# A change to a kernel

A Trainium2 kernel in Tile. Each change is traced through the code before it is run; then its result is given, and at the end why.

## The inputs

From the reference program:

~~~python
D_MODEL = 1024
BATCH = 1
SEQ = 256
DEPTH = 2
HEAD_DIM = 64
GDN_WIDTH = 3 * D_MODEL // 8
CONV_WIDTH = D_MODEL // 4
FOX_WIDTH = D_MODEL - GDN_WIDTH - CONV_WIDTH
MIX_WIDTH = GDN_WIDTH + CONV_WIDTH + FOX_WIDTH
GDN_HEADS = GDN_WIDTH // HEAD_DIM
FOX_HEADS = FOX_WIDTH // HEAD_DIM
GDN_SHORT_CONV = 4
GDN_CHUNK = 64
CONV_KERNEL = 31
FOX_BLOCK = 128
FFN_DENSE = ((8 * D_MODEL // 3 + 127) // 128) * 128
N_EXPERTS = 8
TOP_K = 2
FFN_EXPERT = 7 * D_MODEL // 2
MOE_BLOCK = 128
N_DENSE = (DEPTH + 1) // 2
N_MOE = DEPTH // 2
DEEPNORM_ALPHA = (2 * DEPTH) ** 0.25
DEEPNORM_BETA = (8 * DEPTH) ** -0.25
LN_EPS = 1e-5
NORM_EPS = 1e-6
IN_SIZES = (GDN_WIDTH, GDN_WIDTH, GDN_WIDTH, GDN_HEADS, GDN_HEADS, GDN_WIDTH,
            2 * CONV_WIDTH,
            FOX_WIDTH, FOX_WIDTH, FOX_WIDTH, FOX_HEADS)
IN_COLS = sum(IN_SIZES)
kernel_name = 'hybrid_gdn_conformer_fox_moe_deepnorm'
~~~

The reference program's inputs, by name, type and shape:

~~~text
x: float32 [1, 256, 1024]
w_in: float32 [2, 1024, 3218]
mix_scale: float32 [2, 1024]
w_out: float32 [2, 1024, 1024]
gdn_conv_w: float32 [2, 4, 1152]
gdn_a_log: float32 [2, 6]
gdn_dt_bias: float32 [2, 6]
gdn_norm_w: float32 [2, 64]
cnv_dw_w: float32 [2, 31, 256]
cnv_dw_b: float32 [2, 256]
cnv_ln_g: float32 [2, 256]
cnv_ln_b: float32 [2, 256]
fox_f_bias: float32 [2, 6]
ln_mix_g: float32 [2, 1024]
ln_mix_b: float32 [2, 1024]
ln_ffn_g: float32 [2, 1024]
ln_ffn_b: float32 [2, 1024]
ffn_w1: float32 [1, 1024, 2816]
ffn_w3: float32 [1, 1024, 2816]
ffn_w2: float32 [1, 2816, 1024]
moe_router: float32 [1, 1024, 8]
moe_w1: float32 [1, 8, 1024, 3584]
moe_w3: float32 [1, 8, 1024, 3584]
moe_w2: float32 [1, 8, 3584, 1024]
~~~

## The kernel

This version passes the check below. Parts that the changes do not touch are left out, as marked.

~~~python
from contextlib import ExitStack, nullcontext
import concourse.bass as bass
import concourse.tile as tile
from concourse import mybir
from concourse._compat import with_exitstack
F32 = mybir.dt.float32
F32R = mybir.dt.float32r
I32 = mybir.dt.int32
AF = mybir.ActivationFunctionType
OP = mybir.AluOpType
AX = mybir.AxisListType
PSUM = bass.MemoryType.PSUM
D = 1024
SEQ = 256
# ... lines 15 to 22 left out
FFN_EXPERT = 3584
NE = 8
# ... lines 25 to 31 left out
@with_exitstack
def tile_hybrid_decoder(ctx: ExitStack, tc: tile.TileContext, x_in, w_in, mix_scale, w_out, gdn_conv_w,
                        gdn_a_log, gdn_dt_bias, gdn_norm_w, cnv_dw_w, cnv_dw_b, cnv_ln_g, cnv_ln_b,
                        fox_f_bias, ln_mix_g, ln_mix_b, ln_ffn_g, ln_ffn_b, ffn_w1, ffn_w3, ffn_w2,
                        moe_router, moe_w1, moe_w3, moe_w2, out):
    nc = tc.nc
    V, S, G, T = nc.vector, nc.scalar, nc.gpsimd, nc.tensor
# ... lines 39 to 45 stand in the diff
        stack = ctx.enter_context(ExitStack())
        wp["more"] = stack.enter_context(tc.tile_pool(name=name, bufs=1, side="right", reuse_waits="tile"))
        wp["stack"] = stack
    def fewer_weights():
        wp["stack"].close()
        wp["more"] = None
    iot = mcst.tile([128, 128], F32, name="iot")
    G.iota(iot, pattern=[[1, 128]], base=0, channel_multiplier=-1, allow_small_or_imprecise_dtypes=True)
    ident = cst.tile([128, 128], F32, name="ident")
    V.tensor_scalar(ident, iot, 0.0, None, op0=OP.is_equal)
    upper = mcst.tile([128, 128], F32, name="upper")
    V.tensor_scalar(upper, iot, 0.0, None, op0=OP.is_ge)
    supper = cst.tile([128, 128], F32R, name="supper")
    V.tensor_scalar(supper, iot, 0.0, None, op0=OP.is_gt)
# ... lines 60 to 77 left out
    V.tensor_scalar(up64, jp, 0.0, None, op0=OP.is_ge)
    V.tensor_scalar(id64, jp, 0.0, None, op0=OP.is_equal)
    V.tensor_scalar(msk_dt, up64, 2.0 * BIG, -BIG, op0=OP.mult, op1=OP.add)
    ci = tmp.tile([128, 64], I32, name="ci")
    ri = tmp.tile([128, 64], I32, name="ri")
    G.iota(ci, pattern=[[1, 64]], base=0, channel_multiplier=0)
    G.iota(ri, pattern=[[0, 64]], base=0, channel_multiplier=1)
    V.tensor_scalar(ri, ri, 63, None, op0=OP.bitwise_and)
    V.tensor_tensor(ri, ri, ci, op=OP.bitwise_xor)
# ... lines 87 to 89 left out
    V.tensor_scalar(xlo_, jp, 0.0, None, op0=OP.is_lt)
    V.tensor_mul(xlo_, xlo_, xr)
    lvl = []
    for k in range(6):
# ... lines 94 to 96 left out
        lvl.append(m)
    lvl0t = mcst.tile([128, 64], F32, name="lvl0t")
    V.tensor_scalar(lvl0t, jp, 0.0, None, op0=OP.is_gt)
    V.tensor_mul(lvl0t, lvl0t, xr)
    V.tensor_scalar(lvl0t, lvl0t, 1.0, None, op0=OP.is_equal)
    tmp_stack.close()
# ... lines 103 to 108 left out
    xt = cst.tile([128, NB, D], F32, name="xt")
    for b in range(NB):
        nc.sync.dma_start(xt[:, b, :], x_in[0, b * 128:(b + 1) * 128, :])
    par, small = [], []
    for l in range(2):
        pt = mcst.tile([128, 128], F32, name=f"par{l}")
        sm = mcst.tile([128, 18], F32, name=f"small{l}")
        par.append(pt)
        small.append(sm)
    rt = cst.tile([128, 8, NE], F32, name="rt")
    def load_params(l, q_small):
        q = nc.gpsimd
        rows = mcst.tile([R_ROWS, 128], F32, name="rows", tag="rows", bufs=1)
        for i, t in enumerate((gdn_a_log, gdn_dt_bias, fox_f_bias)):
            q_small.dma_start(small[l][:, 6 * i:6 * i + 6],
                              bass.AP(tensor=t.tensor, offset=t.offset + l * H, ap=[[0, 128], [1, H]]))
        q.dma_start(rows[R_C4:R_C31], gdn_conv_w[l].rearrange("k (i c) -> (k i) c", c=128))
        q.dma_start(rows[R_C31:R_CB], cnv_dw_w[l].rearrange("k (i c) -> (k i) c", c=128))
        q.dma_start(rows[R_CB:R_LG], cnv_dw_b[l].rearrange("(i c) -> i c", c=128))
        q.dma_start(rows[R_LG:R_LB], cnv_ln_g[l].rearrange("(i c) -> i c", c=128))
        q.dma_start(rows[R_LB:R_MS], cnv_ln_b[l].rearrange("(i c) -> i c", c=128))
        q.dma_start(rows[R_MS:R_NW], mix_scale[l].rearrange("(i c) -> i c", c=128))
        for s in range(2):
            q.dma_start(rows[R_NW:R_ROWS, 64 * s:64 * s + 64], gdn_norm_w[l].rearrange("(o c) -> o c", o=1))
        return rows
    def turn_params(l, rows, p):
        T.transpose(p[:, :R_ROWS], rows, ident[:R_ROWS, :R_ROWS])
# ... lines 136 to 140 left out
    def bcast_row(dst, src_row):
        nc.gpsimd.dma_start(dst, bass.AP(tensor=src_row.tensor, offset=src_row.offset, ap=[[0, 128], [1, D]]))
    rows_ = [load_params(0, nc.sync), None]
    def split(src, hi, lo):
        S.activation(hi, src, AF.Copy)
        return V.tensor_sub(lo, src, hi.bitcast(F32))
    def stage(src, a, b, which=None, into=None):
        if which is None:
            which = ("base", "more")[wp["n"] % 2] if wp["more"] else "base"
            wp["n"] += 1
        t = into
        if t is None:
            t = wp[which].tile([128, 2048], F32, name="w", tag="w", bufs=WB[0])
        t = t[:, :a * b].rearrange("p (a b) -> p a b", a=a)
# ... lines 155 to 160 stand in the diff
        for name, n in (("whi", WB[1]), ("wlo", WB[2])):
            if wp["small"] and m <= 1024:
                t = wp["small"].tile([128, 1024], F32R, name=name, tag=name, bufs=1)
            else:
                t = wp[which].tile([128, 2048], F32R, name=name, tag=name, bufs=n)
            r.append(t[:, :m].rearrange("p (a b) -> p a b", a=w.shape[1]))
        d = 2 if w.shape[1] == 2 else 1
        h = w.shape[d] // 2
# ... lines 169 to 174 stand in the diff
    def mm3(o, terms, first, last, wide):
        n = len(terms)
        for i, (a, b) in enumerate(terms):
            T.matmul(o, a[0], b[0], start=first and i == 0, stop=False)
            if wide:
                T.matmul(o, a[1], b[0], start=False, stop=False)
            else:
                T.matmul(o, a[0], b[1], start=False, stop=False)
        for i, (a, b) in enumerate(terms):
            if wide:
                m = T.matmul(o, a[0], b[1], start=False, stop=last and i == n - 1)
            else:
                m = T.matmul(o, a[1], b[0], start=False, stop=last and i == n - 1)
        return m
    def rsqrt_small(dst, src, n, eps, scale, pool):
        m = V.tensor_scalar(dst, src, scale, eps, op0=OP.mult, op1=OP.add)
        G.tensor_tensor(dst, dst, mhalf[:, :n], op=OP.pow)
# ... lines 192 to 195 left out
    xhl = [cst.tile([128, 8, SEQ], F32R, name=n) for n in ("xth", "xtl")]
    def transpose_x(b, mk):
        for g in range(2):
            p = mk()
            for j in range(4):
                k = 4 * g + j
                T.transpose(p[:, j * 128:(j + 1) * 128], xt[:, b, k * 128:(k + 1) * 128], ident)
            pv = p.rearrange("p (j t) -> p j t", j=4)
            hi = xhl[0][:, 4 * g:4 * g + 4, b * 128:(b + 1) * 128]
            lo = xhl[1][:, 4 * g:4 * g + 4, b * 128:(b + 1) * 128]
            S.activation(hi, pv, AF.Copy)
            marks["x"] = V.tensor_sub(lo, pv, hi.bitcast(F32))
    def layer_norm_block(b, y, gam, bet, lp):
        xb = xt[:, b, :]
        r = lp.tile([128, D], F32, name="lnr", tag="lnr", bufs=2) if y else xb
        for h, yy in enumerate(y or ()):
            V.scalar_tensor_tensor(r[:, 512 * h:512 * h + 512], xb[:, 512 * h:512 * h + 512], ALPHA, yy,
                                   op0=OP.mult, op1=OP.add)
# ... lines 214 to 220 left out
        for h in range(2):
            c = slice(512 * h, 512 * h + 512)
            V.scalar_tensor_tensor(r[:, c], r[:, c], mv[:, 0:1], gam[:, c], op0=OP.subtract, op1=OP.mult)
            last = V.scalar_tensor_tensor(xb[:, c], r[:, c], rs, bet[:, c], op0=OP.mult, op1=OP.add)
        return last
    def mixer(l):
        W = w_in[l].rearrange("(j p) c -> p j c", p=128)
        P = par[l]
        if wp["more"]:
            fewer_weights()
        with ExitStack() as es:
# ... lines 232 to 235 left out
            wp["small"] = gp
            def columns(c0, n):
                return load(W[:, :, c0:c0 + n], 8, n)
# ... lines 239 to 248 left out
            def put_mixed(i, t, src, f):
                hi, lo = mix[0][:, i, t], mix[1][:, i, t]
# ... lines 251 to 381 left out
            def normed(cvs, name, factor, mul=None):
# ... lines 383 to 385 left out
                for i in range(3):
                    hs = slice(2 * i, 2 * i + 2)
# ... lines 388 to 396 left out
                for i in range(3):
                    hs = slice(2 * i, 2 * i + 2)
# ... lines 399 to 421 left out
            def in_chunk(b, left, name):
                p = g1(), g1()
                for h in range(H):
                    hp, i = h % 2, h // 2
                    hs = slice(64 * hp, 64 * hp + 64)
# ... lines 427 to 564 left out
            def fox_heads(tiles):
                for i in tiles:
# ... lines 567 to 572 left out
                    for hp in range(2):
                        h = 2 * i + hp
                        hs = slice(64 * hp, 64 * hp + 64)
                        nb = gp.tile([128, 384], F32, name="nb", tag="nb", bufs=3)
# ... lines 577 to 593 left out
                        pt = f1()
# ... lines 595 to 609 left out
            def recurrence():
# ... lines 611 to 631 left out
                for b in range(NB):
# ... lines 633 to 635 left out
                    for c in range(2):
# ... lines 637 to 640 left out
                        else:
                            pve, pvo = g1(), g1()
                            for h in range(H):
                                hp, i = h % 2, h // 2
                                hs = slice(64 * hp, 64 * hp + 64)
# ... lines 646 to 651 left out
                            for h in range(H):
                                hp, i = h % 2, h // 2
                                hs = slice(64 * hp, 64 * hp + 64)
# ... lines 655 to 724 left out
            done = None
            def out_proj(k, b):
# ... lines 727 to 729 left out
                hi, lo = wo[k]
                for hf in range(2):
                    cc = slice(512 * hf, 512 * hf + 512)
# ... lines 733 to 743 left out
            with after("norm"):
# ... lines 745 to 749 left out
                if l == 1:
                    with after("xT"):
                        for b in range(NB):
                            split(xt[:, b, :], xh[:, b, :], xl[:, b, :])
    xh, xl = [t.rearrange("p a b -> p (a b)").rearrange("p (b d) -> p b d", b=NB) for t in xhl]
    logits = cst.tile([128, NB, NE], F32, name="logits")
    def route(b, mk, lp):
        xT = lp.tile([128, 8, 128], F32, name="xT", tag="xT", bufs=2)
        for g in range(2):
            p = mk()
            for j in range(4):
                k = 4 * g + j
                T.transpose(p[:, 128 * j:128 * j + 128], xt[:, b, 128 * k:128 * k + 128], ident)
            pv = p.rearrange("p (j t) -> p j t", j=4)
            marks["xT"] = S.activation(xT[:, 4 * g:4 * g + 4, :], pv, AF.Copy)
        p = mk()
        for j in range(8):
            T.matmul(p[:, :NE], xT[:, j, :], rt[:, j, :], start=(j == 0), stop=(j == 7))
        V.tensor_copy(logits[:, b, :], p[:, :NE])
    def dense_ffn(l):
# ... lines 770 to 773 left out
        with ExitStack() as es:
            gp = es.enter_context(tc.tile_pool(name="ffn", bufs=1, reuse_waits="tile"))
            ps = es.enter_context(tc.tile_pool(name="fps", bufs=1, space=PSUM, reuse_waits="tile"))
            gam = gp.tile([128, D], F32, name="gam")
            bta = gp.tile([128, D], F32, name="bta")
            bcast_row(gam, ln_ffn_g[l])
            bcast_row(bta, ln_ffn_b[l])
            py = [[ps.tile([128, 512], F32, name="py", tag="py", bufs=4) for hf in range(2)] for b in range(NB)]
            nf = FFN_DENSE // 128
            def down(w2, hs, g, bs=range(NB)):
                for b in bs:
                    t = slice(b * 128, b * 128 + 128)
                    for hf in range(2):
                        cc = slice(512 * hf, 512 * hf + 512)
                        mm3(py[b][hf], [((hh[:, t], hl[:, t]), (w2[0][:, a, cc], w2[1][:, a, cc]))
                                        for a, (hh, hl) in enumerate(hs)], g == 0, g == nf // 2 - 1, True)
            pend = None
            for g in range(nf // 2):
                with after("x") if g == 1 else nullcontext():
                    w1, w3 = [load(w[:, :, 256 * g:256 * g + 256], 8, 256, None if g else "more") for w in (W1, W3)]
                hs = []
                for a in range(2):
                    ph = ps.tile([128, 2, SEQ], F32, name="ph", tag="ph", bufs=4)
                    for m, w in ((0, w1), (1, w3)):
                        mm3(ph[:, m, :], [((w[0][:, j, a * 128:a * 128 + 128], w[1][:, j, a * 128:a * 128 + 128]),
                                           (xhl[0][:, j, :], xhl[1][:, j, :])) for j in range(8)], True, True, False)
                    h = gp.tile([128, SEQ], F32, name="h", tag="h", bufs=3)
                    S.activation(h, ph[:, 0, :], AF.Silu)
                    V.tensor_mul(h, h, ph[:, 1, :])
                    hh = gp.tile([128, SEQ], F32R, name="hh", tag="hh", bufs=5)
                    hl = gp.tile([128, SEQ], F32R, name="hl", tag="hl", bufs=5)
                    split(h, hh, hl)
                    hs.append((hh, hl))
                if pend and g < nf // 2 - 1:
                    down(*pend)
                    pend = None
                with after("x") if g == 0 else nullcontext():
                    w2 = load(W2[:, 2 * g:2 * g + 2, :], 2, D)
                last, pend = pend, (w2, hs, g)
            n = None
            for b in range(NB):
                for pd in (last, pend):
                    down(*pd, [b])
                with tc.issue_after(n.ins) if n else nullcontext():
                    n = layer_norm_block(b, py[b], gam, bta, gp)
            marks["norm"] = n
            with after("norm"):
                for b in range(NB):
# ... lines 822 to 827 stand in the diff
            def t1():
                return ps.tile([128, 512], F32, name="t1", tag="t1", bufs=2)
            experts = {0: 0}
            order_i = gp.tile([128, 2 * NE + 1], I32, name="order_i")
            class Job:
                def __init__(self, k, n, base=0):
                    self.k, self.n, self.base = k, n, base
                    self.x = None
                def rows(self, w):
                    if self.k not in experts:
                        experts[self.k] = nc.values_load(
                            order_i[0:1, self.k:self.k + 1], engines=[mybir.EngineType.SP], min_val=0, max_val=NE - 1,
                            skip_runtime_bounds_check_because="a rank of 8 experts")
                    e = experts[self.k]
                    w = w[li, e:e + 1] if isinstance(e, int) else w[li, bass.ds(e, 1)]
                    return w.rearrange("o (j p) f -> p (o j) f", p=128)
                def ys(self):
                    return [ps.tile([128, 512], F32, name="py", tag="py", bufs=6) for hf in range(2)]
            NF = FFN_EXPERT // 512
            def first_pieces(jb, w, f):
                w = jb.rows(w)
                return [(w[:, j:j + 4, 512 * f:512 * f + 512], 4, 512) for j in (0, 4)]
# ... lines 850 to 856 stand in the diff
            spare = [spare[0][:, :2048], spare[0][:, 2048:], gp.tile([128, 2048], F32, name="spare", tag="xg", bufs=2)]
            early = [stage(*s, which=("more", "base")[i // 2]) for i, s in enumerate(piece_list[:4])]
            early[:2] = [parts(s) for s in early[:2]]
            early += [stage(*s) for s in piece_list[4:10]]
            early += [stage(*s, into=t) for s, t in zip(piece_list[10:], spare)]
            def fetch(*src):
                nonlocal early
                if not early:
                    return load(*src)
                w = early.pop(0)
                return w if isinstance(w, list) else parts(w)
            sel = gp.tile([128, NB, NE], F32R, name="sel")
            gate = gp.tile([128, NB, NE], F32, name="gate")
            later = gp.tile([128, NE, NE], F32, name="later")
            G.iota(later, pattern=[[1, NE], [-1, NE]], base=0, channel_multiplier=0,
                   allow_small_or_imprecise_dtypes=True)
# ... lines 873 to 880 stand in the diff
                other = v[:, :, None, :].to_broadcast(sh)
                own = v[:, :, :, None].to_broadcast(sh)
                gt = gp.tile(sh, F32, name="gt", tag="gt", bufs=1)
                eq = gp.tile(sh, F32, name="eq", tag="eq", bufs=1)
                V.tensor_tensor(gt, other, own, op=OP.is_gt)
                V.tensor_tensor(eq, other, own, op=OP.is_equal)
                V.tensor_mul(eq, eq, later[:, None].to_broadcast(sh))
                V.tensor_add(gt, gt, eq)
                V.tensor_reduce(dst, gt, axis=AX.X, op=OP.add)
            rank = gp.tile([128, NB, NE], F32, name="rank")
            ranks(rank, logits, NB)
            V.tensor_scalar(sel, rank, 2.0, None, op0=OP.is_lt)
            p = t1()
            own = sel.rearrange("p b e -> p (b e)")
            T.matmul(p[:, 0:2 * NE], supper, own, start=True, stop=False)
            T.matmul(p[:, NE:2 * NE], ones_r, sel[:, 0, :], start=False, stop=True)
            T.matmul(p[:, 2 * NE:4 * NE], ones_r, own, start=True, stop=True)
            pos = gp.tile([128, NB, NE], F32, name="pos")
            V.scalar_tensor_tensor(pos, p[:, :2 * NE].rearrange("p (b e) -> p b e", b=NB), 1.0, sel.bitcast(F32),
                                   op0=OP.add, op1=OP.mult)
# ... lines 901 to 909 stand in the diff
            def chore(n=1):
                while chores and n:
                    n -= 1
                    if next(chores[0][1], "end") == "end":
                        chores.pop(0)
            def finish(jb):
                while any(jb is c[0] for c in chores):
                    chore()
            def bank(tag):
# ... lines 919 to 935 stand in the diff
                        for b in range(NB):
                            for src in (xh, xl):
                                T.matmul(p[:w], oh[:, b, :w], src[:, b, 512 * hf:512 * hf + 512],
                                         start=(b == 0 and src is xh), stop=(b == NB - 1 and src is xl))
                        S.activation(xs[hf][:w], p[:w], AF.Copy)
                        yield
                    for hf in range(2):
# ... lines 943 to 949 stand in the diff
                    pt = bank(tag)
                    for b in range(NB):
                        T.transpose(pt[:, 128 * b:128 * b + 128], oh[:, b, :].bitcast(F32), ident)
                    ohT = gp.tile([128, NB, 128], F32R, name="ohT", tag="ohT", bufs=5)
                    V.tensor_copy(ohT, pt[:, :256].rearrange("p (b t) -> p b t", b=NB))
                    jb.ohT.append(ohT)
                    yield
            def scatter(jb, tag):
                def halves(hf):
                    r = []
                    for y in jb.y:
                        t = gp.tile([128, 2, 512], F32R, name="yT", tag="hT", bufs=4)
                        split(y[hf], t[:, 0], t[:, 1])
                        r.append(t)
                    return r
                def spread(b, hf, ys):
                    cc = slice(512 * hf, 512 * hf + 512)
                    p = bank(tag)
                    for i, (ohT, y) in enumerate(zip(jb.ohT, ys)):
                        T.matmul(p, ohT[:, b, :], y[:, 0], start=(i == 0), stop=False)
                        T.matmul(p, ohT[:, b, :], y[:, 1], start=False, stop=(i == len(ys) - 1))
                    V.scalar_tensor_tensor(xt[:, b, cc], p, gatej[:, b, jb.k:jb.k + 1], xt[:, b, cc],
                                           op0=OP.mult, op1=OP.add)
                if len(jb.y) == 1:
                    ys = [halves(0), halves(1)]
                    yield
                    for b in range(NB):
                        for hf in range(2):
                            spread(b, hf, ys[hf])
                            yield
                else:
                    for hf in range(2):
                        ys = halves(hf)
                        yield
                        for b in range(NB):
# ... lines 985 to 991 stand in the diff
                    T.matmul(o, flat(a), b[0], start=first and i == 0, stop=False)
                for a, b in terms:
                    T.matmul(o[:64], a[:, 0, :], b[1], start=False, stop=False)
                a, b = terms[-1]
                T.matmul(o, flat(a), b[0], start=first and n == 1, stop=last)
            def first(jb, w, f):
                p = bank("t1")
                for j, src in zip((0, 4), first_pieces(jb, w, f)):
                    hi, lo = fetch(*src)
                    mm3(p, [((jb.x[:, j + q, 0, :], jb.x[:, j + q, 1, :]), (hi[:, q, :], lo[:, q, :]))
                            for q in range(4)], j == 0, j == 4, True)
                return p
            def second(jb, hT, f):
                if f == 0:
                    jb.y = [jb.ys()]
                for q, src in zip((0, 2), second_pieces(jb, f)):
                    hi, lo = fetch(*src)
                    for hf in range(2):
                        cc = slice(512 * hf, 512 * hf + 512)
                        mm3(jb.y[0][hf], [((hT[:, 0, q + k, :], hT[:, 1, q + k, :]), (hi[:, k, cc], lo[:, k, cc]))
                                          for k in range(2)], f == 0 and q == 0, f == NF - 1 and q == 2, True)
            def one_by_one(jobs, then=()):
                pend = None
                for jb, nxt in zip(jobs, [[j] for j in jobs[1:]] + [list(then)]):
                    if jb.x is None:
                        chores.append((jb, gather(jb, "py")))
                    for f in range(NF):
                        if f == 0:
                            finish(jb)
                        p1 = first(jb, moe_w1, f)
                        chore()
                        p3 = first(jb, moe_w3, f)
                        h = gp.tile([128, 512], F32, name="h", tag="h", bufs=2)
                        S.activation(h, p1, AF.Silu)
                        V.tensor_mul(h, h, p3)
                        chore()
                        if pend:
                            second(*pend)
                            if f == 0:
                                chores.append((pend[0], scatter(pend[0], "py")))
                                chore()
                        pt = bank("t1")
                        for q in range(4):
                            T.transpose(pt[:, 128 * q:128 * q + 128], h[:, 128 * q:128 * q + 128], ident)
                        hT = gp.tile([128, 1024], F32R, name="hT", tag="hT", bufs=4)
                        hT = hT.rearrange("p (s q t) -> p s q t", q=4, s=2)
                        split(pt.rearrange("p (q t) -> p q t", q=4), hT[:, 0], hT[:, 1])
                        pend = (jb, hT, f)
                        if f == NF - 4:
# ... lines 1041 to 1130 stand in the diff
            with tc.issue_after(marks["gathered"].ins):
                early[2:4] = [parts(s) for s in early[2:4]]
            mx = gp.tile([128, NB, 2], F32, name="mx")
            V.tensor_reduce(mx[:, :, 0:1], logits, axis=AX.X, op=OP.max)
            V.tensor_sub(gate, logits, mx[:, :, 0:1].to_broadcast([128, NB, NE]))
            S.activation(gate, gate, AF.Exp)
            V.tensor_mul(gate, gate, sel.bitcast(F32))
            V.tensor_reduce(mx[:, :, 1:2], gate, axis=AX.X, op=OP.add)
            V.reciprocal(mx[:, :, 1:2], mx[:, :, 1:2])
            V.tensor_mul(gate, gate, mx[:, :, 1:2].to_broadcast([128, NB, NE]))
            with after("xT"):
                for b in range(NB):
                    S.activation(xt[:, b, :], xt[:, b, :], AF.Copy, scale=ALPHA)
            key = gp.tile([128, 1, NE], F32, name="key")
            V.tensor_copy(key[:, 0, :], cnt)
            V.memset(key[:, :, 0:1], 1.0e6)
            erank = gp.tile([128, 1, NE], F32, name="erank")
            ranks(erank, key, 1)
            job = gp.tile(sq, F32, name="job")
            V.tensor_tensor(job, erank.to_broadcast(sq), e_idx[:, :, None].to_broadcast(sq),
                            op=OP.is_equal)
            by = gp.tile(sq, F32, name="by")
            def by_job(dst, v):
                V.tensor_mul(by, job, v[:, None, :].to_broadcast(sq))
                V.tensor_reduce(dst, by, axis=AX.X, op=OP.add)
            order = gp.tile([128, 2 * NE + 1], F32, name="order")
            by_job(order[:, 0:NE], e_idx)
            for b in range(NB):
# ... lines 1159 to 1170 stand in the diff
            gam, bta = norm[:, :D], norm[:, D:2 * D]
# ... lines 1172 to 1178 stand in the diff
            n = None
            for b in range(NB):
                with tc.issue_after(n.ins) if n else nullcontext():
                    n = layer_norm_block(b, None, gam, bta, gp)
                for h in range(2):
                    c = slice(512 * h, 512 * h + 512)
                    nc.sync.dma_start(out[0, b * 128:(b + 1) * 128, c], xt[:, b, c])
# ... lines 1186 to 1190 left out
    mixers.close()
    moe(1)
_INS = ['x', 'w_in', 'mix_scale', 'w_out', 'gdn_conv_w', 'gdn_a_log', 'gdn_dt_bias', 'gdn_norm_w', 'cnv_dw_w',
        'cnv_dw_b', 'cnv_ln_g', 'cnv_ln_b', 'fox_f_bias', 'ln_mix_g', 'ln_mix_b', 'ln_ffn_g', 'ln_ffn_b',
        'ffn_w1', 'ffn_w3', 'ffn_w2', 'moe_router', 'moe_w1', 'moe_w3', 'moe_w2']
_OUTS = [((1, 256, 1024), 'float32')]
def kernel(**inputs):
# ... lines 1198 to 1200 left out
    from concourse import mybir as _mybir
    from concourse.bass_utils import run_bass_kernel_spmd as _run
    nc = _bacc.Bacc("TRN2", target_bir_lowering=False, num_devices=1)
    arrays, args = {}, []
    for name in _INS:
        a = _np.ascontiguousarray(inputs[name])
        arrays[f"in_{name}_dram"] = a
        args.append(nc.dram_tensor(f"in_{name}_dram", a.shape, _mybir.dt.from_np(a.dtype), kind="ExternalInput").ap())
    for i, (shape, dtype) in enumerate(_OUTS):
        dt = _mybir.dt.from_np(_np.dtype(dtype))
        args.append(nc.dram_tensor(f"out_{i}_dram", shape, dt, kind="ExternalOutput").ap())
# ... lines 1212 to 1215 left out
~~~

## The check

Each version is built for the chip and then run in the instruction-level simulator with its race detector on. The run must end, and the outputs must be finite and agree with the reference within bounds. A version can fail by a data race, a semaphore race, a deadlock, NaN or inf, wrong values, a read of memory that it has not written, or a refusal by the build. The simulator fills memory that was never written with NaN and refuses most reads of bytes that still belong to an earlier tile. Tile gives a tile its slot at its first write; tiles of one tag take their slots in the order in which the code first writes them, while other ready work may be reordered; a deadlock over slots is found when the kernel is built.

## Change 1, to the kernel above

~~~diff
--- before.py
+++ after.py
@@ -39,7 +39,7 @@
     cst = ctx.enter_context(tc.tile_pool(name="cst", bufs=1))
     mixers = ctx.enter_context(ExitStack())
     mcst = mixers.enter_context(tc.tile_pool(name="mcst", bufs=1, reuse_waits="tile"))
-    wp = {"more": None, "small": None, "n": 0,
+    wp = {"more": None, "small": None, "n": 0, "whole": False,
           "base": ctx.enter_context(tc.tile_pool(name="wgt", bufs=1, side="right", reuse_waits="tile"))}
     WB = (3, 2, 2)
     def more_weights(name):
@@ -155,6 +155,8 @@
         nc.sync.dma_start(t, src)
         return which, t
     def parts(staged):
+        if wp["whole"]:
+            return whole_parts(staged)
         which, w = staged
         r = []
         m = w.shape[1] * w.shape[2]
@@ -169,6 +171,15 @@
         for c in (slice(0, h), slice(h, 2 * h)):
             c = (slice(None),) * d + (c,)
             split(w[c], *[t[c] for t in r])
+        return r
+    def whole_parts(staged):
+        which, w = staged
+        m = w.shape[1] * w.shape[2]
+        r = []
+        for name, n in (("whi", WB[1]), ("wlo", WB[2])):
+            t = wp[which].tile([128, 2048], F32R, name=name, tag=name, bufs=n)
+            r.append(t[:, :m].rearrange("p (a b) -> p a b", a=w.shape[1]))
+        split(w, *r)
         return r
     def load(*args):
         return parts(stage(*args))
@@ -822,6 +833,7 @@
                     transpose_x(b, lambda: ps.tile([128, 512], F32, name="pxT", tag="ph", bufs=4))
     def moe(l):
         li = l // 2
+        wp["whole"] = True
         with ExitStack() as es:
             gp = es.enter_context(tc.tile_pool(name="moe", bufs=1, reuse_waits="tile"))
             ps = es.enter_context(tc.tile_pool(name="eps", bufs=1, space=PSUM, reuse_waits="tile"))
@@ -850,7 +862,7 @@
             def second_pieces(jb, f):
                 W2 = jb.rows(moe_w2)
                 return [(W2[:, 4 * f + q:4 * f + q + 2, :], 2, D) for q in (0, 2)]
-            main = [Job(0, 128), Job(1, 256)] + [Job(k, 128 if k < 5 else 64) for k in range(2, NE)]
+            main = [Job(0, 128), Job(1, 192), Job(2, 128)] + [Job(k, 64) for k in range(3, NE)]
             piece_list = [s for f in range(3) for w in (moe_w1, moe_w3) for s in first_pieces(main[0], w, f)]
             piece_list[8:8] = second_pieces(main[0], 0)
             spare = [gp.tile([128, 4096], F32, name="spare", tag="xb", bufs=1)]
@@ -873,8 +885,8 @@
             V.tensor_scalar(later, later, 0.0, None, op0=OP.is_gt)
             e_idx = gp.tile([128, NE], F32, name="e_idx")
             G.iota(e_idx, pattern=[[1, NE]], base=0, channel_multiplier=0, allow_small_or_imprecise_dtypes=True)
-            slots = gp.tile([128, SEQ], F32, name="slots")
-            G.iota(slots, pattern=[[1, SEQ]], base=1, channel_multiplier=0, allow_small_or_imprecise_dtypes=True)
+            slots = gp.tile([128, SEQ + 64], F32, name="slots")
+            G.iota(slots, pattern=[[1, SEQ + 64]], base=1, channel_multiplier=0, allow_small_or_imprecise_dtypes=True)
             sq = [128, NE, NE]
             def ranks(dst, v, n):
                 sh = [128, n, NE, NE]
@@ -901,9 +913,6 @@
             cnt = gp.tile([128, NE], F32, name="cnt")
             V.tensor_copy(cnt, p[:, 2 * NE:3 * NE])
             V.tensor_add(cnt, cnt, p[:, 3 * NE:4 * NE])
-            pair = gp.tile([128, 2, 64], F32, name="pair")
-            V.tensor_copy(pair, slots[:, None, :64].to_broadcast([128, 2, 64]))
-            pair = pair.rearrange("p s t -> p (s t)")
             posj = gp.tile([128, NB, NE], F32, name="posj")
             gatej = gp.tile([128, NB, NE], F32, name="gatej")
             chores = []
@@ -919,17 +928,19 @@
                 return ps.tile([128, 512], F32, name=tag, tag=tag, bufs={"t1": 2, "py": 6}[tag])
             def gather(jb, tag, pos=posj):
                 n, k = jb.n, jb.k
-                big = n == 256
-                w = min(n, 128)
+                big = n > 128
                 x = gp.tile([128, 4096 if big else 2048], F32R, name="x", tag="xb" if big else "xg",
                             bufs=1 if big else 2)
                 jb.x = x = x[:, :16 * n].rearrange("p (j s t) -> p j s t", j=8, s=2)
                 jb.ohT = []
-                for c in range(n // w):
+                for c in range(0, n, 128):
+                    w = min(n - c, 128)
                     oh = gp.tile([128, NB, 128], F32R, name="oh", tag="oh", bufs=2)
-                    row = pair if n == 64 else slots[:, jb.base + 128 * c:jb.base + 128 * c + 128]
                     for b in range(NB):
-                        V.tensor_scalar(oh[:, b, :], row, pos[:, b, k:k + 1], None, op0=OP.is_equal)
+                        dst, row = oh[:, b, :], slots[:, jb.base + c:jb.base + c + w]
+                        if w == 64:
+                            dst, row = dst.rearrange("p (s t) -> p s t", s=2), row[:, None, :].to_broadcast([128, 2, 64])
+                        V.tensor_scalar(dst, row, pos[:, b, k:k + 1], None, op0=OP.is_equal)
                     xs = [gp.tile([128, 512], F32, name="xs", tag="h", bufs=2) for hf in range(2)]
                     for hf in range(2):
                         p = bank(tag)
@@ -943,7 +954,7 @@
                         p = bank(tag)
                         for j in range(4):
                             T.transpose(p[:, w * j:w * j + w], xs[hf][:w, 128 * j:128 * j + 128], ident[:w, :w])
-                        cut = x[:, 4 * hf:4 * hf + 4, :, w * c:w * c + w]
+                        cut = x[:, 4 * hf:4 * hf + 4, :, c:c + w]
                         marks["gathered"] = split(p[:, :4 * w].rearrange("p (j t) -> p j t", j=4),
                                                   cut[:, :, 0], cut[:, :, 1])
                         yield
@@ -985,7 +996,7 @@
                             spread(b, hf, ys)
                             yield
             def flat(a):
-                return a.rearrange("p s t -> p (s t)")
+                return a
             def mm_packed(o, terms, first, last):
                 n = len(terms)
                 for i, (a, b) in enumerate(terms[:-1]):
@@ -1041,90 +1052,105 @@
                             chores.extend((j, gather(j, "py")) for j in nxt)
                         chore()
                 return pend
-            def side_by_side(big, small, pend):
-                n = FFN_EXPERT // 256
-                steps = [(jb, f) for jb in small for f in range(n)]
-                late = big_late = None
+            def packed(jobs, tag):
+                pend = None
+                def close(jb, h, f):
+                    pt = bank("t1")[:, :256].rearrange("p (q t) -> p q t", q=4)
+                    for q in range(4):
+                        T.transpose(pt[:, q, :], h[:, 128 * q:128 * q + 128], ident[:64, :64])
+                    sT = gp.tile([128, 4, 2, 64], F32R, name="sT", tag="hT", bufs=4)
+                    split(pt, sT[:, :, 0, :], sT[:, :, 1, :])
+                    if f == 0:
+                        jb.y = [jb.ys()]
+                    for q, src in zip((0, 2), second_pieces(jb, f)):
+                        hi, lo = load(*src)
+                        for hf in range(2):
+                            cc = slice(512 * hf, 512 * hf + 512)
+                            mm_packed(jb.y[0][hf], [(sT[:, q + k], (hi[:, k, cc], lo[:, k, cc])) for k in range(2)],
+                                      f == 0 and q == 0, f == NF - 1 and q == 2)
+                        yield
+                    if f == NF - 1:
+                        chores.append((jb, scatter(jb, tag)))
+                        chore()
+                for n, jb in enumerate(jobs):
+                    if jb.x is None:
+                        chores.append((jb, gather(jb, tag)))
+                    for f in range(NF):
+                        if f == 0:
+                            finish(jb)
+                        both = gp.tile([64, 2, 512], F32, name="both", tag="both", bufs=2)
+                        for m, w in enumerate((moe_w1, moe_w3)):
+                            p = bank("t1")
+                            for j, src in zip((0, 4), first_pieces(jb, w, f)):
+                                hi, lo = load(*src)
+                                mm_packed(p, [(jb.x[:, j + q], (hi[:, q, :], lo[:, q, :])) for q in range(4)],
+                                          j == 0, j == 4)
+                                yield
+                            S.activation(both[:, m], p[64:], AF.Copy)
+                            V.tensor_add(both[:, m], both[:, m], p[:64])
+                            if m == 0:
+                                S.activation(both[:, 0], both[:, 0], AF.Silu)
+                            chore()
+                        V.tensor_mul(both[:, 0], both[:, 0], both[:, 1])
+                        if pend:
+                            yield from close(*pend)
+                        pend = (jb, both[:, 0], f)
+                        if f == NF - 3 and n + 1 < len(jobs):
+                            chores.append((jobs[n + 1], gather(jobs[n + 1], tag)))
+                        chore()
+                yield from close(*pend)
+            def wide(big):
+                n, nt = FFN_EXPERT // 256, big.n
+                before = None
                 for f in range(n + 1):
-                    now = steps[3 * f:3 * f + 3]
                     if f < n:
-                        hT = gp.tile([128, 2, 2, SEQ], F32R, name="jT", tag="hT", bufs=4)
+                        hT = gp.tile([128, 2, 2, nt], F32R, name="jT", tag="hT", bufs=4)
                         ws = [load(big.rows(w)[:, :, 256 * f:256 * f + 256], 8, 256) for w in (moe_w1, moe_w3)]
                         if f == 0:
                             finish(big)
                         for a in range(2):
-                            p = bank("t1").rearrange("p (m t) -> p m t", m=2)
+                            p = bank("t1")[:, :2 * nt].rearrange("p (m t) -> p m t", m=2)
                             for m, w in enumerate(ws):
                                 mm3(p[:, m, :], [((w[0][:, j, a * 128:a * 128 + 128], w[1][:, j, a * 128:a * 128 + 128]),
                                                   (big.x[:, j, 0, :], big.x[:, j, 1, :])) for j in range(8)],
                                     True, True, False)
-                            h = gp.tile([128, SEQ], F32, name="h", tag="h", bufs=2)
+                            h = gp.tile([128, nt], F32, name="h", tag="h", bufs=2)
                             S.activation(h, p[:, 0, :], AF.Silu)
                             V.tensor_mul(h, h, p[:, 1, :])
                             split(h, hT[:, a, 0, :], hT[:, a, 1, :])
-                    if f == 0:
+                            yield
+                    if f > 0:
+                        if f == 1:
+                            big.y = [big.ys() for g in range(2)]
+                        hi, lo = load(big.rows(moe_w2)[:, 2 * f - 2:2 * f, :], 2, D)
+                        for hf in range(2):
+                            cc = slice(512 * hf, 512 * hf + 512)
+                            ws = [(hi[:, k, cc], lo[:, k, cc]) for k in range(2)]
+                            mm3(big.y[0][hf], [((before[:, k, 0, :128], before[:, k, 1, :128]), ws[k]) for k in range(2)],
+                                f == 1, f == n, True)
+                            mm_packed(big.y[1][hf], [(before[:, k, :, 128:], ws[k]) for k in range(2)], f == 1, f == n)
+                        if f == n:
+                            chores.append((big, scatter(big, "t1")))
+                            chore()
+                        yield
+                    if f < n:
+                        before = hT
+            def side_by_side(big, small, pend):
+                a, b = wide(big), packed(small, "t1")
+                na, nb = 3 * (FFN_EXPERT // 256), 6 * NF * len(small)
+                done = 0
+                for i in range(na):
+                    next(a)
+                    if i == 0:
                         second(*pend)
                         chores.append((pend[0], scatter(pend[0], "py")))
                         chore()
-                    else:
-                        if f == 1:
-                            big.y = [big.ys() for g in range(2)]
-                        hi, lo = load(big.rows(moe_w2)[:, 2 * f - 2:2 * f, :], 2, D)
-                        for g, y in enumerate(big.y):
-                            t = slice(128 * g, 128 * g + 128)
-                            for hf in range(2):
-                                cc = slice(512 * hf, 512 * hf + 512)
-                                mm3(y[hf], [((big_late[:, k, 0, t], big_late[:, k, 1, t]), (hi[:, k, cc], lo[:, k, cc]))
-                                            for k in range(2)], f == 1, f == n, True)
-                        if f == n:
-                            chores.append((big, scatter(big, "t1")))
-                            chore()
-                    if f < n:
-                        big_late = hT
-                    if late:
-                        hs, before = late
-                        pt = bank("t1")[:, :384].rearrange("p (q t) -> p q t", q=6)
-                        for q in range(6):
-                            T.transpose(pt[:, q, :], hs[:, q // 2, 0, 128 * (q % 2):128 * (q % 2) + 128],
-                                        ident[:64, :64])
-                        sT = gp.tile([128, 6, 2, 64], F32R, name="hT", tag="hT", bufs=4)
-                        split(pt, sT[:, :, 0, :], sT[:, :, 1, :])
-                    if now:
-                        both = gp.tile([64, 3, 2, 256], F32, name="both", tag="both", bufs=1)
-                    for i in range(3):
-                        if now:
-                            jb, fs = now[i]
-                            if jb.x is None:
-                                chores.append((jb, gather(jb, "t1")))
-                            ws = [load(jb.rows(w)[:, :, 256 * fs:256 * fs + 256], 8, 256) for w in (moe_w1, moe_w3)]
-                            finish(jb)
-                            p = bank("t1").rearrange("p (m t) -> p m t", m=2)
-                            for m, w in enumerate(ws):
-                                mm_packed(p[:, m, :], [(jb.x[:, j], (w[0][:, j, :], w[1][:, j, :])) for j in range(8)],
-                                          True, True)
-                            S.activation(both[:, i], p[64:], AF.Copy)
-                            V.tensor_add(both[:, i], both[:, i], p[:64])
-                        chore()
-                        if late:
-                            jb, fs = before[i]
-                            if fs == 0:
-                                jb.y = [jb.ys()]
-                            hi, lo = load(jb.rows(moe_w2)[:, 2 * fs:2 * fs + 2, :], 2, D)
-                            for hf in range(2):
-                                cc = slice(512 * hf, 512 * hf + 512)
-                                mm_packed(jb.y[0][hf], [(sT[:, 2 * i + k], (hi[:, k, cc], lo[:, k, cc]))
-                                                        for k in range(2)],
-                                          fs == 0, fs == n - 1)
-                            if fs == n - 1:
-                                chores.append((jb, scatter(jb, "t1")))
-                                chore()
-                    if now:
-                        S.activation(both[:, :, 0, :], both[:, :, 0, :], AF.Silu)
-                        V.tensor_mul(both[:, :, 0, :], both[:, :, 0, :], both[:, :, 1, :])
-                        late = (both, now)
-                        for jb, _ in steps[3 * f + 3:3 * f + 9]:
-                            if jb.x is None and not any(jb is c[0] for c in chores):
-                                chores.append((jb, gather(jb, "t1")))
+                    while done * na < (i + 1) * nb and next(b, "end") != "end":
+                        done += 1
+                for _ in a:
+                    pass
+                for _ in b:
+                    pass
                 chore(100)
             for _ in gather(main[0], "t1", pos):
                 pass
@@ -1159,12 +1185,14 @@
                 by_job(posj[:, b, :], pos[:, b, :])
                 by_job(gatej[:, b, :], gate[:, b, :])
             by_job(order[:, NE:2 * NE], cnt)
-            V.tensor_scalar(order[:, 2 * NE:], order[:, NE + 5:NE + 6], 64.0, None, op0=OP.add)
+            V.tensor_scalar(order[:, 2 * NE:], order[:, NE + 3:NE + 4], 64.0, None, op0=OP.add)
+            V.scalar_tensor_tensor(order[:, 2 * NE:], order[:, NE + 1:NE + 2], -64.0, order[:, 2 * NE:],
+                                   op0=OP.add, op1=OP.max)
             for k in (0, 2):
                 V.tensor_tensor(order[:, 2 * NE:], order[:, 2 * NE:], order[:, NE + k:NE + k + 1], op=OP.max)
             V.tensor_copy(order_i, order)
-            pend = one_by_one([main[k] for k in (0, 2, 3, 4)], [main[1], main[5]])
-            side_by_side(main[1], main[5:], pend)
+            pend = one_by_one([main[k] for k in (0, 2)], [main[1], main[3]])
+            side_by_side(main[1], main[3:], pend)
             over = nc.values_load(order_i[0:1, 2 * NE:2 * NE + 1], min_val=0, max_val=SEQ,
                                   skip_runtime_bounds_check_because="a count of 256 tokens")
             norm = gp.tile([128, 4096], F32, name="norm", tag="xb", bufs=1)
@@ -1172,7 +1200,7 @@
             bcast_row(gam, ln_ffn_g[l])
             bcast_row(bta, ln_ffn_b[l])
             with tc.If(over > 128):
-                pend = one_by_one([Job(k, 128, 128) for k in (0, 2, 3)] + [Job(k, 128, 64) for k in (5, 6, 7)])
+                pend = one_by_one([Job(k, 128, 192 if k == 1 else 128 if k < 3 else 64) for k in range(NE)])
                 second(*pend)
                 chores.append((pend[0], scatter(pend[0], "t1")))
                 chore(100)
~~~

### Trace

1. The hunks in order.
- `wp` gains `"whole": False`.
- `parts` diverts to the new `whole_parts` (tags `whi`, `wlo`, one split for 2048 columns). `moe` sets the flag.
- `main` capacities become 128, 192, 128, then 64 for k=3..7.
- `slots` grows from 256 to 320 columns. `pair` is removed.
- `gather` walks `range(0, n, 128)` with w 128 or 64. `cut` is indexed by `c`.
- `flat` returns its argument unchanged.
- `side_by_side` becomes two generators, `packed` and `wide`. `both` goes from `[64, 3, 2, 256]` with bufs=1 to `[64, 2, 512]` with bufs=2. `jT` uses 192 columns. `sT` is `[128, 4, 2, 64]`.
- The overflow count, the `one_by_one` list and the overflow jobs change.

2. Does `whole_parts` give callers the same form? It returns `[hi, lo]`, so `fetch`'s `isinstance(w, list)` and `hi, lo = load(*src)` hold. `split(w, *r)` writes all m columns of both before any matmul reads them. The flag is set only at the start of `moe`, which is called last. This closes.

3. Gather for job 1, n=192: c=0 has w=128, and c=128 has w=64. In the second trip `dst` is `[128, 2, 64]` and `row` is `slots[:, 128:192]`, repeated twice, so all 128 columns of `oh[:, b, :]` are written before `T.transpose(... oh[:, b, :] ...)` reads them. `cut` covers columns 0..127, then 128..191, of x. The largest overflow slice is `Job(1, 128, 192)`, columns 192..319 of 320. In bounds.

4. Are all tokens covered? Jobs 1.. are sorted by count and the counts total 512. Job 3 therefore has at most 170, below 64+128=192; jobs 0 and 2 reach 256 and job 1 reaches 320. The flag is max(c3+64, c1-64, c0, c2) > 128, exactly c3>64, c1>192, c0>128 or c2>128. The value stays at or below 256. The arithmetic closes.

5. The packed sums: `flat(a)` yields 128 stationary columns (hi then lo). Rows 0..63 add `a[:, 0, :]` times `b[1]`, and rows 64..127 hold lo times hi weights. `ohT` has its rows duplicated, so the scatter adds both halves. For the big job `before[:, k, :, 128:]` has steps of 192, which explains why `flat` no longer merges dims. The SBUF page of the Trainium skill allows later dims as element steps along a partition; whether the builder takes a two-dim stationary operand is not shown by the printed lines, so nothing rests on it.

6. Step counts: `wide` yields 2 + 13*3 + 1 = 42, and `packed` yields 40 for its first job, 42 for each later one, and 2 in the closing `close`, 210 in all. That is five packed steps per wide step, matching `na` and `nb`.

7. Can weight slots run out, as `wide` holds two pairs over a yield? Consecutive loads alternate pools, so one of two `whi` slots in each pool is held; packed loads use the other and finish with their matmuls. This closes.

8. PSUM: `t1` has 2 banks and `py` 6, eight in all. Packed's `p` is held over a yield; wide's `p` is read within its step; `close` and the chores take transient ones. For `py`, main[2]'s scatter spreads in packed f=0 and f=1 before `jb.y = [jb.ys()]` at the close of f=0. Thereafter big holds 4 and a small job 2. The next small job's `ys` follows the previous one's `halves`. No seventh bank is needed.

9. Tag `hT`, 4 slots: two jT plus two `yT` during a small scatter. At the next sT, the chores have reached spread b=1, hf=0, which frees the first `yT`. The live set is jT, jT, yT, sT: exactly four.

10. Tag `h`, 2 slots: can `wide` ask for `h` while both `xs` are live? In the third packed job f=5 starts at step 112, and after step 115 both `xs` of gather(main[6]) are written. 115 is a multiple of 5, so wide step 23 (f=8, a=0) does allocate `h` then. Release of `xs[0]` needs a `t1` bank after packed's `p` and wide's `p`. Packed's `p` depends only on its own loads and `both`, not on `h`, so it can drain first; the transposes then run and free `xs[0]`. No cycle provided this ready work is reordered, which the check permits.

11. Other slots: `xg` holds two x at most (main[2] with main[3], then neighbours). `ohT` holds big's two plus at most two or so of 5. `finish(big)` consumes the last chore of big's gather, and the next `chore()` sets `main[3].x` before `packed` tests `jb.x is None`. Closed.

12. Space: is there room for the growth? `both` goes from 6144 to 2*4096 = 8192 bytes, +2048; `slots` +256; `pair` -512. Net +1792 bytes per partition. The total is near the limit, so it is added up.
- Weights: each pool has 3*8192 + 2*8192 + 2*8192 = 57344; base and more together 114688. `which=("more", "base")` in `early` shows both are open.
- `cst`: ident 512, supper 512, xt 8192, rt 256, xhl 16384, logits 64, together 25920. `ones_r`, allocated in a left-out line, serves as a 128-column fp32r stationary operand and would add 512: 26432.
- `moe` large tags: xb 16384, xg 16384, hT 16384, h 4096, oh 2048, ohT 5120, both 8192, together 68608.
- `moe` small: slots 1280, gt and eq 1024, later, job and by 768, the remaining order, key, gate, pos and rank tiles 664, together 3736.

13. The sum is 114688 + 26432 + 68608 + 3736 = 213464. The SBUF page gives about 208 KiB usable after the DMA scratch, 212992 if taken as exact. The old version came to 211672, which fits by 1320; the new one exceeds by 472, before layer-norm statistics or any other constant in left-out lines. None of the counted tiles can share bytes: each tag keeps its own slots while its pool is open. The uncertainty is the exact reserve and the left-out `ones_r`.

14. Weighing: the arithmetic, slots and banks trace clean, with the `h` meeting at step 115 the riskiest ordering; packed's `p` draining on its own closes it. The byte sum is the one place where the change crosses a limit, and it would be met at build, before any run. The forecast is a refusal for space, held with moderate confidence because the reserve is stated only approximately.

Verdict before the run: the build refuses it (chance of passing: 42 in 100).

### Result

The version was refused by the build.

~~~text
AssertionError: matmul: the stationary operand (lhsT) lowers to [[768, 128], [192, 2], [1, 64]], which must be a [K, M] pattern with exactly one free dimension (got 3 dims including the partition dim); slice or rearrange lhsT so its free dims merge (the compiler back end: "RHS AP can only have one free dimension")
  line 1195, in moe: side_by_side(main[1], main[3:], pend)
  line 1143, in side_by_side: next(a)
  line 1131, in wide: mm_packed(big.y[1][hf], [(before[:, k, :, 128:], ws[k]) for k in range(2)], f == 1, f == n)
  line 1003, in mm_packed: T.matmul(o, flat(a), b[0], start=first and i == 0, stop=False)
~~~

## Trying a fix

Step 5 saw this operand and left open whether it builds. The message's `[192, 2]` and `[1, 64]` are the hi and lo tails `before[:, k, :, 128:]`, which the changed `flat` no longer merges. A repair can make those 128 columns adjacent inside `jT`; the other packed operands already are.

~~~diff
--- before.py
+++ after.py
@@ -997,5 +997,5 @@
                             yield
             def flat(a):
-                return a
+                return a.rearrange("p s t -> p (s t)")
             def mm_packed(o, terms, first, last):
                 n = len(terms)
@@ -1105,5 +1105,5 @@
                 for f in range(n + 1):
                     if f < n:
-                        hT = gp.tile([128, 2, 2, nt], F32R, name="jT", tag="hT", bufs=4)
+                        hT = gp.tile([128, 2, 2 * nt], F32R, name="jT", tag="hT", bufs=4)
                         ws = [load(big.rows(w)[:, :, 256 * f:256 * f + 256], 8, 256) for w in (moe_w1, moe_w3)]
                         if f == 0:
@@ -1118,5 +1118,6 @@
                             S.activation(h, p[:, 0, :], AF.Silu)
                             V.tensor_mul(h, h, p[:, 1, :])
-                            split(h, hT[:, a, 0, :], hT[:, a, 1, :])
+                            split(h[:, :128], hT[:, a, :128], hT[:, a, 256:])
+                            split(h[:, 128:], hT[:, a, 128:192], hT[:, a, 192:256])
                             yield
                     if f > 0:
@@ -1127,7 +1128,8 @@
                             cc = slice(512 * hf, 512 * hf + 512)
                             ws = [(hi[:, k, cc], lo[:, k, cc]) for k in range(2)]
-                            mm3(big.y[0][hf], [((before[:, k, 0, :128], before[:, k, 1, :128]), ws[k]) for k in range(2)],
+                            mm3(big.y[0][hf], [((before[:, k, :128], before[:, k, 256:]), ws[k]) for k in range(2)],
                                 f == 1, f == n, True)
-                            mm_packed(big.y[1][hf], [(before[:, k, :, 128:], ws[k]) for k in range(2)], f == 1, f == n)
+                            mm_packed(big.y[1][hf], [(before[:, k, 128:256].rearrange("p (s t) -> p s t", s=2), ws[k])
+                                                     for k in range(2)], f == 1, f == n)
                         if f == n:
                             chores.append((big, scatter(big, "t1")))
~~~

Each row of `jT` now holds hi head, hi tail, lo tail, lo head in 128, 64, 64 and 128 columns. The tail pair is 128 adjacent columns, so `flat` merges it, and every column is written before it is read. The tile keeps 768 columns, so no space is added. The open risks are faults hidden so far: step 13's sum of 213464 bytes against about 212992, and the meeting on tag `h` in step 10. A pass is somewhat likelier than not. Chance of passing: 62 in 100.

The patched version was refused by the build.

~~~text
ValueError: Not enough space for pool "moe" with 70.96875 kb per partition, max_allocated=0 in MemoryType.SB. There was 69.46875 kb per partition left
  Pool allocated at kernel.py:838
  line 1243, in kernel: tile_hybrid_decoder(tc, *args)
~~~

### A second try, on top of the first

The run shows that the first fault is gone: the refused operand no longer appears, and a space fault that it hid now shows. Pool "moe" asks for 70.96875 kb per partition, 72672 bytes, where 69.46875 kb, 71136 bytes, were left: 1536 too many. Change 1 added 256 bytes for `slots`, removed 512 with `pair`, and took `both` from 6144 to 2 * 4096 = 8192 bytes, the line that tips it. After `V.tensor_mul` only `both[:, 0]` is wanted, until the next round's `close`, yet the slot also keeps the 2048 bytes of `both[:, 1]`. At most three halves are live: the pending product and the two of the current round. A repair has to free 1536 bytes; three half slots take 6144 and free 2048, leaving both `packed` rounds overlapped as written.

~~~diff
--- before.py
+++ after.py
@@ -1079,5 +1079,5 @@
                         if f == 0:
                             finish(jb)
-                        both = gp.tile([64, 2, 512], F32, name="both", tag="both", bufs=2)
+                        both = [gp.tile([64, 512], F32, name="both", tag="both", bufs=3) for m in range(2)]
                         for m, w in enumerate((moe_w1, moe_w3)):
                             p = bank("t1")
@@ -1087,13 +1087,13 @@
                                           j == 0, j == 4)
                                 yield
-                            S.activation(both[:, m], p[64:], AF.Copy)
-                            V.tensor_add(both[:, m], both[:, m], p[:64])
+                            S.activation(both[m], p[64:], AF.Copy)
+                            V.tensor_add(both[m], both[m], p[:64])
                             if m == 0:
-                                S.activation(both[:, 0], both[:, 0], AF.Silu)
+                                S.activation(both[0], both[0], AF.Silu)
                             chore()
-                        V.tensor_mul(both[:, 0], both[:, 0], both[:, 1])
+                        V.tensor_mul(both[0], both[0], both[1])
                         if pend:
                             yield from close(*pend)
-                        pend = (jb, both[:, 0], f)
+                        pend = (jb, both[0], f)
                         if f == NF - 3 and n + 1 < len(jobs):
                             chores.append((jobs[n + 1], gather(jobs[n + 1], tag)))
~~~

The pool falls to 72672 - 2048 = 70624 bytes, 512 below the 71136 left. A new half waits at most for the product that the previous `close` transposed or for one freed by `V.tensor_mul`; both releases stand earlier in the code, so three slots add no cycle. What remains is the order of `h`, `hT` and the `t1` banks, which no run has yet reached, and the numeric result. That makes a pass likely but not safe. Chance of passing: 70 in 100.

The patched version passed the check.

The patched version passed: at these inputs `jT`, the slots and the banks hold in the simulator; it was not run on a chip. The patch cures both faults. The capacities, the whole-weight splits and the two generators stay. `flat` goes back to its merging form, and the two full `both` slots become three halves. The price is two calls of `split` per `h` where one stood, and offsets 128, 192 and 256 that fit only `nt` = 192. No run tested the three `both` slots apart from the new `jT` layout.

## Why change 1 failed

The first message gives the rule of the build for a matmul without a DoubleRow `perf_mode`: a stationary operand must have exactly one free dimension once its dims are merged. Two dims merge only where the outer step equals the inner count times the inner step; the tails need a step of 64. Before the change `mm_packed` met only operands whose hi and lo halves were 64 apart, and the big job gave `mm3` plain 128-column slices.

The second fault, in the pool, was hidden by the first. In one pool every tag keeps `bufs` slots, each the size of its largest tile, so a half that is finished early is still paid for while its other half lives. Before the change `both` had one slot of 6144 bytes, and by the second message's figures the pool then fitted with 256 bytes to spare. Both faults are met when the kernel is built.

On a chip. The build refuses this version, so no program exists and nothing reaches a chip.

The trace in hindsight. The forecast of a refusal for space was half right: that fault was real, but the operand pattern was refused first. Step 5 had the 192 step in hand and dropped it with "nothing rests on it"; the first refusal rests on it.

Step 14's "the one place where the change crosses a limit" is false, since `before[:, k, :, 128:]` crosses one too. Steps 12 and 13 had the right kind of fault and the right growth, 1792 bytes, but an excess of 472 where the run gave 1536, and for the old version a margin of 1320 where the run's figures leave 256. Their `moe` tags come to 72344 bytes, 328 below what the pool asked for; the other 736 lie outside that sum's count of the pool, in the guess at `ones_r`, other left-out lines or the approximate limit. The pass of the patched version agrees with the slot and bank closings of steps 8 to 10.

To carry over. When a change passes a new slice as the stationary operand of a matmul without a DoubleRow `perf_mode`, write out its steps and counts and check that the free dims merge into one; a tail cut from rows longer than the tail does not merge. A fault found there does not clear a space sum that is also over: mend both.
